# A change to a kernel

A Trainium2 kernel in Tile. Each change is traced through the code before it is run; then its result is given, and at the end why.

## The inputs

From the reference program:

~~~python
D_MODEL = 1024
BATCH = 1
SEQ = 256
DEPTH = 1
MLA_HEADS = 8
MLA_NOPE = 64
MLA_ROPE = 32
MLA_V = 64
MLA_QK = MLA_NOPE + MLA_ROPE
MLA_Q_RANK = 256
MLA_KV_RANK = 128
RET_HEADS = 4
RET_DK = 64
RET_DV = 128
CHUNK = 128
Q_BLOCK = 128
D_FF = 4 * D_MODEL
ROPE_BASE = 10000.0
EPS = 1e-5
MLA_WIDTH = MLA_HEADS * MLA_V
RET_WIDTH = RET_HEADS * RET_DV
MIX_WIDTH = MLA_WIDTH + RET_WIDTH
ALPHA = (2.0 * DEPTH) ** 0.25
BETA = (8.0 * DEPTH) ** -0.25
IN_SPLITS = (MLA_Q_RANK, MLA_KV_RANK, MLA_ROPE,
             RET_HEADS * RET_DK, RET_HEADS * RET_DK, RET_WIDTH, RET_WIDTH)
IN_WIDTH = sum(IN_SPLITS)
IN_OFFSETS = tuple(int(v) for v in np.cumsum(IN_SPLITS)[:-1])
N_META = 16
DN_HEADS = 4
DN_HEAD_DIM = 128
DN_WIDTH = DN_HEADS * DN_HEAD_DIM
DN_CONV = 4
DN_CHUNK = 64
SB_HEADS = 8
SB_HEAD_DIM = 64
SB_WIDTH = SB_HEADS * SB_HEAD_DIM
SB_BLOCK = 128
N_BRANCH = 2
IN_COLS = 4 * DN_WIDTH + 2 * DN_HEADS + 3 * SB_WIDTH + N_BRANCH * D_MODEL
COL_DN_V0 = 2 * DN_WIDTH
def setup_inputs(seed=0):
    out = dict(first_inputs(seed))
    for name, value in second_inputs(seed + 1).items():
        if name != "x":
            out[name + "_2"] = value
    return out
def setup_inputs(seed=0):
    import zlib
    import numpy as np
    out = dict(_drawn_inputs(seed))
    spreads = {}
    factors = {'b_ada': 5.507,
     'mla_q_norm': 8.0,
     'w_uq': 5.159,
     'mla_kv_norm': 8.0,
     'ret_gn_g': 8.0,
     'ret_gn_b': 33.669,
     'ln2_b': 2.765,
     'meta_tokens_2': 4.302,
     'b_gate_2': 8.0,
     'dn_a_log_2': 4.862,
     'dn_norm_g_2': 8.0,
     'ln1_b_2': 2.687,
     'router_group_b_2': 28.537,
     'router_expert_b_2': 32.023,
     'ln2_b_2': 2.852}
    for name, (base, spread) in spreads.items():
        noise = np.random.default_rng([zlib.crc32(name.encode()), seed]).standard_normal(out[name].shape)
        drawn = base * np.exp(spread * noise) if base else spread * noise
        out[name] = __import__('jax').numpy.asarray(drawn.astype(out[name].dtype))
    for name, factor in factors.items():
        out[name] = (out[name] * factor).astype(out[name].dtype)
    return out
~~~

## The kernel

This version passes the check below. Parts that the changes do not touch are left out, as marked.

~~~python
import math
from functools import partial
from itertools import chain, cycle
from contextlib import ExitStack, nullcontext
import numpy as np
import concourse.bass as bass
from concourse import mybir
F32 = mybir.dt.float32
F32R = mybir.dt.float32r
I32 = mybir.dt.int32
AF = mybir.ActivationFunctionType
ALU = mybir.AluOpType
AX = mybir.AxisListType
P = 128
D = 1024
KD = D // P
T = 256
META = 16
TM = T + META
NH = 8
DFF = 4096
NE = 32
FE = 256
CAP = 64
STATIC, TOP = 6, 2
NR = NE - STATIC
ZW = 2 * META + 3 * P
EPS = 1e-5
RMS_EPS = 1e-6
ALPHA = 2.0 ** 0.25
NEG = -1e30
PI = math.pi
IN_COLS = 5640
# ... lines 34 to 40 stand in the diff
COLS = {}
CONSTS = {}
def _pack(parts, table):
    off, out = 0, []
    for name, a in parts:
        table[name] = (off, a.shape[1])
        off += a.shape[1]
        out.append(a)
    return np.ascontiguousarray(np.concatenate(out, axis=1))
def shape_constants():
    f = np.float32
    i = np.arange(P)
    r, c = i[:, None], i[None, :]
    eye = (r == c).astype(f)
    inv16 = (10000.0 ** ((-np.arange(16, dtype=f) / f(16)).astype(np.float64))).astype(f)
# ... lines 56 to 117 left out
def layout(inp):
# ... lines 119 to 125 left out
    parts = [
# ... lines 127 to 137 left out
    out["cols"] = _pack(parts, COLS)
    rows = [a["ln_in_g"], a["ln_in_b"], a["ln1_g"][0], a["ln1_b"][0], a["ln2_g"][0], a["ln2_b"][0],
            a["ln_emb_g_2"], a["ln_emb_b_2"], a["ln1_g_2"][0], a["ln1_b_2"][0], a["ln2_g_2"][0], a["ln2_b_2"][0]]
# ... lines 141 to 161 left out
    kr = w[:, 384:416]
    krs = np.concatenate([kr[:, 16:], kr[:, :16]], 1)
    out["w_in"] = np.ascontiguousarray(np.concatenate(
        [w[:, 1440:1952], w[:, 0:384], kr, krs, kr, krs, w[:, 416:928]], axis=1)).reshape(KD, P, 1536)
# ... lines 166 to 168 left out
    for h in range(NH):
        nope, x1, x2 = w[:, h, :64], w[:, h, 64:80], w[:, h, 80:]
        heads += [nope, x1, x2, x2, x1] if h % 2 == 0 else [x1, x2, x2, x1, nope]
# ... lines 172 to 192 left out
class Core:
    def __init__(self, tc, es, ap, out, probe=None):
# ... lines 195 to 197 left out
        self.n, self.slots, self.cuts, self.wx = 0, -1, 0, None
        self.line = None
        self.cp = self.pool(es, "const")
        self.sm = self.pool(es, "small")
        self.pp = es.enter_context(self.tc.tile_pool(name="psum", bufs=1, space=bass.MemoryType.PSUM, reuse_waits="tile"))
        self.kp = self.pool(es, "keep")
    def pool(self, es, name, side=None):
        return es.enter_context(self.tc.tile_pool(name=name, bufs=1, side=side, reuse_waits="tile"))
    def psum(self, **streams):
        self.streams = {n: cycle(b) for n, b in streams.items()}
    def ps(self, name, ring="D"):
        self.n += 1
        return self.pp.tile([P, 512], F32, tag=f"bank{next(self.streams[ring])}", name=f"{name}_{self.n}", bufs=1)
    def work(self, shape, name, ring=None, dt=F32):
# ... lines 212 to 215 left out
        return sp.tile([P] + list(shape), dt, tag=f"ring{ring}", name=f"{name}_{self.n}", bufs=rings[ring])
    def keep(self, shape, name, bufs, dt=F32):
        self.n += 1
        return self.kp.tile([P] + list(shape), dt, tag=name, name=f"{name}_{self.n}", bufs=bufs)
    def small(self, n=8, dt=F32):
        self.n += 1
        return self.sm.tile([P, n], dt, tag=f"s{n}", name=f"s{n}_{self.n}", bufs=24 if n <= 8 else 64 // n)
    def col(self, name, i=0, n=1):
        o, _ = COLS[name]
# ... lines 225 to 231 left out
        self.nc.scalar.dma_start(self.cst, self.ap[name])
    def raw(self, n=2048):
        self.n += 1
        return self.rawp.tile([P, 2048], F32, tag="raw", name=f"raw_{self.n}", bufs=self.raw_slots)[:, :n]
    def load(self, src, kc, n):
        t = self.raw(kc * n)
        self.nc.sync.dma_start(t, src)
        return t.rearrange("p (k n) -> p k n", k=kc)
    def split(self, t, kc, n, pool=()):
        parts = []
        for i in range(-(-kc * n // 1024)):
            self.piece(parts, t, i, kc * n, i in pool)
        return self.pieces(parts, n)
    def piece(self, parts, t, i, size, pool):
        nc = self.nc
# ... lines 247 to 253 stand in the diff
        (nc.gpsimd if pool else nc.vector).tensor_tensor(l[:, :w], f, h[:, :w].bitcast(F32), op=ALU.subtract)
        parts.append((h, l))
    def pieces(self, parts, n):
        def get(k, cols):
            at = k * n + cols.start
            h, l = parts[at // 1024]
            o = at % 1024
            c = slice(o, o + cols.stop - cols.start)
            return h[:, c], l[:, c]
        return get
    def slab(self, src, kc, n):
        return self.split(self.load(src, kc, n), kc, n)
    def mm3(self, out, sh, sl, mh, ml, first, last):
        mm = self.nc.tensor.matmul
        mm(out, sh, mh, start=first, stop=False)
        mm(out, sh, ml, start=False, stop=False)
        return mm(out, sl, mh, start=False, stop=last)
    def mm(self, out, lhsT, rhs, first=True, last=True):
        with self.tc.issue_after(self.line) if self.line else nullcontext():
            i = self.nc.tensor.matmul(out, lhsT, rhs, start=first, stop=last).ins
# ... lines 274 to 276 left out
    def transpose(self, out, src):
        n = src.partition_size()
        with self.tc.issue_after(self.line) if self.line else nullcontext():
            i = self.nc.tensor.transpose(out, src, self.ident[:n, :n]).ins
# ... lines 281 to 289 left out
    def stats(self, src, rows=P, out=None):
        nc = self.nc
        self.n += 1
        st = self.sm.tile([P, 2, 6], F32, tag="bn", name=f"bn_{self.n}", bufs=4)
# ... lines 294 to 301 left out
    def norm(self, out, src, rows=P, scalar=False):
# ... lines 303 to 310 left out
    def spread(self, out, src, nm):
        nc = self.nc
        v, sq = self.small(), self.work([D], "sq", 2048, dt=mybir.dt.bfloat16)
        nc.scalar.activation(sq, src, AF.Square, bias=nm, accum_out=v[:, 0:1])
        nc.vector.tensor_scalar(v[:, 1:2], v[:, 0:1], 1.0 / D, EPS, op0=ALU.mult, op1=ALU.add)
        return nc.gpsimd.tensor_tensor(out, v[:, 1:2], self.mhalf[:, 0:1], op=ALU.pow).ins
# ... lines 317 to 325 left out
    def setup(self):
# ... lines 327 to 345 left out
        self.xh = [self.work([D], "xh", "xh") for t in range(2)]
        for t in range(2):
            self.norm(self.xh[t], self.xin[t])
# ... lines 349 to 396 left out
    def split_act(self, hi, lo, f):
        self.nc.vector.tensor_copy(hi, f)
        return self.nc.vector.tensor_tensor(lo, f, hi.bitcast(F32), op=ALU.subtract).ins
    def split_psum(self, hi, lo, p):
        self.nc.scalar.copy(hi, p)
        self.nc.vector.tensor_tensor(lo, p, hi.bitcast(F32), op=ALU.subtract)
# ... lines 403 to 406 left out
    def proj_in(self):
        nc, ap = self.nc, self.ap
        acc = [self.ps("acc", "acc") for _ in range(6)]
        self.hT = [self.keep([KD, TM], f"hT{s}", 1, dt=F32R) for s in "hl"]
        hh, hl = self.hT
        def modulated(k):
            wa = self.mod1(k) if k else self.wa
            pa = self.ps("ada")
            for half in range(2):
                for g in range(4):
                    kk = 2 * g + half
                    self.mm(pa[32 * g:32 * g + 32, :256], self.cact[:, kk:kk + 1].to_broadcast([P, 32]), wa[:, kk, :],
                            half == 0, half == 1)
            rows = self.work([256], "adarow")
            copied = nc.scalar.copy(rows, pa[:, :256]).ins
# ... lines 422 to 430 left out
            for t in range(2):
                self.transpose(px[:, t * P:(t + 1) * P], self.xh[t][:, k * P:(k + 1) * P])
            h = self.work([T], "hchunk")
            nc.vector.tensor_scalar(h, px[:, :T], a, b, op0=ALU.mult, op1=ALU.add)
            return copied, self.split_act(hh[:, k, :T], hl[:, k, :T], h)
# ... lines 436 to 439 left out
        for k in range(KD):
            if k < KD - 1:
                last = modulated(k + 1)
                nxt = weights(k + 1)
            for at, f in ((0, self.constants), (3, self.angles), (4, self.masks)):
                if k == at:
                    with self.tc.issue_after(last[0]), self.tc.issue_after(last[1]):
# ... lines 447 to 463 left out
    def first_mixers(self, qc, krp, rr, sg, res):
        nc, ap = self.nc, self.ap
        hh, hl = self.hT
        pk = self.ps("kr", "mla")
        self.mm(pk[:, :T], self.const("selk"), krp)
        kr = self.work([T], "krp")
        nc.scalar.copy(kr, pk[:, :T])
        rv = self.work([2, 512], "rv")
        pv = [self.ps("rv") for _ in range(2)]
# ... lines 473 to 484 left out
        psum = self.ps("ss", "ret")
# ... lines 486 to 495 left out
        diag = self.work([4, P], "rmsd")
        nc.vector.tensor_tensor(diag, self.ident[:, None, :].to_broadcast([P, 4, P]), v[:, 4:8, None].to_broadcast([P, 4, P]), op=ALU.mult)
        rs = self.ps("rb", "ret")
        self.mm(rs, self.ones, diag.rearrange("p i t -> p (i t)"))
        rs = rs.rearrange("p (j t) -> p j t", j=2)
        cn = qc
        for j in range(3):
            g = self.col("q_norm", j) if j < 2 else self.col("kv_norm")
            nc.vector.scalar_tensor_tensor(cn[:, j, :], qc[:, j, :], g, rs[:, j // 2, :], op0=ALU.mult, op1=ALU.mult)
        ch, cl = (self.work([3, T], f"cn{s}", dt=F32R) for s in "hl")
        self.split_act(ch, cl, cn)
        self.mT = [self.work([2, 4, T], f"mT{s}", dt=F32R) for s in "ar"]
        vt = self.work([2, 512], "vt")
        gt1 = self.work([D], "gt", "gt")
        ret = self.retention(rr, rv, sg)
        ada = chain(self.gate_row(gt1, 0), self.mod2())
        heads = [self.mla(i, uq, ukv, ch, cl, kr, vt) for i in range(NH // 2)]
        for i in range(NH // 2 + 2):
            for j in (i, i - 1, i - 2):
                if 0 <= j < NH // 2:
                    next(heads[j], None)
                    next(ada, None)
                    if i > 1:
# ... lines 519 to 532 stand in the diff
    def mla(self, i, uq, ukv, ch, cl, kr, vt):
        nc = self.nc
        scale = 96.0 ** -0.5
        pq = self.ps("q", "mla")
        for j in range(2):
            for k in range(2):
                b = slice((2 * i + j) * P, (2 * i + j + 1) * P)
                self.mm3(pq[:, j * T:(j + 1) * T], *uq(k, b), ch[:, k, :], cl[:, k, :], k == 0, k == 1)
        pk = self.ps("kn", "mla")
        b = slice(i * P, (i + 1) * P)
        self.mm3(pk[:, :T], *ukv(0, b), ch[:, 2, :], cl[:, 2, :], True, True)
        qq, kk = self.work([2, T], "qq"), self.work([2, T], "kk")
        lo, hi = slice(0, 64), slice(64, P)
        for j, (no, ro) in enumerate(((lo, hi), (hi, lo))):
# ... lines 547 to 553 stand in the diff
            z = pz[j]
            self.mm(z[:, :P], qq[:, j, :P], kk[:, j, :P], True, False)
            self.mm(z[:, :P], self.identr, self.amask, False, True)
            self.mm(z[:, P:3 * P], qq[:, j, P:], kk[:, j, :], True, False)
            self.mm(z[:, 2 * P:3 * P], self.identr, self.amask, False, True)
        p = self.work([2, 3 * P], "p")
        m, sums = self.small(), self.small()
        for j in range(2):
            nc.vector.reduce_max(m[:, 2 * j:2 * j + 1], pz[j][:, :P], axis=AX.X)
            nc.vector.reduce_max(m[:, 2 * j + 1:2 * j + 2], pz[j][:, P:3 * P], axis=AX.X)
        nc.vector.tensor_scalar(m[:, :4], m[:, :4], -scale, None, op0=ALU.mult)
        for j in range(2):
            for t, c in enumerate((slice(0, P), slice(P, 3 * P))):
                e = 2 * j + t
                nc.scalar.activation(p[:, j, c], pz[j][:, c], AF.Exp, bias=m[:, e:e + 1], scale=scale,
                                     accum_out=sums[:, e:e + 1])
        r = self.small()
        nc.vector.reciprocal(r[:, :4], sums[:, :4])
# ... lines 572 to 578 stand in the diff
            pt = self.ps("pt", "mla")
            for n in range(3):
                self.transpose(pt[:, n * P:(n + 1) * P], p[:, j, n * P:(n + 1) * P])
            if j:
                nc.scalar.copy(pT[:, j, :], pt[:, :3 * P])
            else:
                nc.vector.tensor_copy(pT[:, j, :], pt[:, :3 * P])
        po = self.ps("o", "mla")
        for c in range(2):
            for j in range(2):
                h = 2 * i + j
                o = po[64 * j:64 * j + 64, :T]
                if c == 0:
                    self.mm(o, vt[:, 0, h * 64:(h + 1) * 64], pT[:, j, :T], True, False)
                else:
                    self.mm(o[:, P:], vt[:, 1, h * 64:(h + 1) * 64], pT[:, j, T:], False, True)
        self.split_psum(self.mT[0][:, 0, i, :], self.mT[0][:, 1, i, :], po[:, :T])
    def retention(self, rr, rv, sg):
# ... lines 597 to 610 left out
        for h in range(4):
            rows = slice(64 * (h % 2), 64 * (h % 2) + 64)
            q, k = rot[rows, h // 2, :], rot[rows, 2 + h // 2, :]
            pz = self.ps("rs", "ret")
# ... lines 615 to 622 left out
        on = [self.work([4, P], "on", "ret") for _ in range(2)]
        for t in range(2):
            po = self.ps("ro", "ret")
# ... lines 626 to 631 left out
            bs = self.sm.tile([P, 4, 6], F32, tag="rbn", name=f"rbn_{self.n}", bufs=2)
            mv = self.sm.tile([P, 4, 2], F32, tag="rmv", name=f"rmv_{self.n}", bufs=2)
# ... lines 634 to 672 left out
        rows = self.work([512], "gtrow", "ada")
        nc.vector.tensor_tensor(rows, pa, br, op=ALU.add)
# ... lines 675 to 689 left out
        rows = self.work([512], "gtrow", "ada")
        nc.vector.tensor_tensor(rows, pa, br, op=ALU.add)
# ... lines 692 to 694 left out
            self.mm(pg, self.ident[:, 64 + 32 * i:65 + 32 * i].to_broadcast([P, P]), rows)
            c = self.gain[:, i * 512:(i + 1) * 512]
            nc.vector.scalar_tensor_tensor(c, pg, 1.0, c, op0=ALU.add, op1=ALU.mult)
        pt = self.ps("mod2t")
        for j in range(4):
            self.transpose(pt[:, j * P:(j + 1) * P], rows[:, j * P:(j + 1) * P])
        v = pt.rearrange("p (j g r) -> p g j r", j=4, g=4)[:, :, :, 0]
        b = self.small()
        r = lambda a: a.rearrange("p (g j) -> p g j", g=2)
        nc.vector.scalar_tensor_tensor(r(b), v[:, 2:4], 1.0, r(self.col("ln1_b", 0, KD)), op0=ALU.add, op1=ALU.mult)
        nc.vector.tensor_tensor(r(b), r(b), v[:, 0:2], op=ALU.add)
        pt = self.ps("mod2b")
        self.transpose(pt[:KD, :P], b)
        self.shift = self.work([P], "shift", "ada")[:KD]
        nc.scalar.copy(self.shift, pt[:KD, :P])
# ... lines 710 to 722 stand in the diff
            k = 2 * j + i
            for nh in halves:
                n = slice(nh * 512, (nh + 1) * 512)
                self.mm3(py[nh], mT[k][0][:, s], mT[k][1][:, s], *w(i, n), first and i == 0, last and i == 1)
    def attend_out(self, gt1, res):
        nc, ap = self.nc, self.ap
        mT = [[m[:, s, k, :] for s in range(2)] for m in self.mT for k in range(4)]
        py = [[self.ps("y", "acc") for _ in range(2)] for _ in range(2)]
        slab = lambda j: self.slab(ap["w_out"][j], 2, D)
        for j in range(2, 4):
            w = slab(j)
            for t in range(2):
                self.out_part(py[t], mT, t, w, j, j == 2, False)
        ws = [slab(j) for j in range(2)]
        self.hT = [self.keep([KD, TM], f"hT{s}", 1, dt=F32R) for s in "hl"]
        self.rs = self.cp.tile([P, KD], F32, name="rs")
        ys, diag = [], []
        for t in range(2):
            s = self.small()
            for nh in range(2):
# ... lines 743 to 745 left out
                self.gated(res[t], n, py[t][nh], gt1, s[:, nh:nh + 1])
            nc.vector.tensor_scalar(s[:, 2:3], s[:, 0:1], s[:, 1:2], -1.0 / D, op0=ALU.add, op1=ALU.mult)
            ys.append(self.work([D], "x"))
            nc.vector.scalar_tensor_tensor(ys[t], res[t], s[:, 2:3], self.gain, op0=ALU.add, op1=ALU.mult)
            self.spread(self.rs[:, t:t + 1], res[t], s[:, 2:3])
            diag.append(self.diagonal(self.rs[:, t:t + 1])[0])
            nc.vector.tensor_tensor(self.rs[:, 2 + t:3 + t], s[:, 2:3], self.rs[:, t:t + 1], op=ALU.mult)
        gt2 = self.work([D], "gt", "gt")
        gate = self.gate_row(gt2, 1)
        for _ in range(4):
            next(gate)
        px = self.biased(self.shift)
        for t in range(2):
            self.features(t, px[t], ys[t], diag[t])
        for _ in gate:
            pass
        for t in range(2):
            nc.scalar.activation(res[t], res[t], AF.Identity, bias=self.rs[:, 2 + t:3 + t], scale=self.rs[:, t:t + 1])
        self.xh = res
        return gt2
    def gated(self, res, n, p, gate, total):
# ... lines 767 to 769 left out
        nc.vector.scalar_tensor_tensor(res[:, n], r, 1.0, res[:, n], op0=ALU.mult, op1=ALU.add, accum_out=total)
    def feed_forward(self, gt2):
# ... lines 772 to 774 left out
        acc = [[self.ps("ff", "acc") for _ in range(2)] for _ in range(2)]
        nf = DFF // 256
        hidden = {}
        def first(n):
            w = self.split(load(n), KD, 256)
# ... lines 780 to 785 left out
            sq = self.work([512], "ffs")
            nc.vector.tensor_tensor(sq, r, r, op=ALU.mult)
            h, l = (self.work([2, T], f"ff{s}", dt=F32R) for s in "hl")
            sqv = sq.rearrange("p (b t) -> p b t", b=2)
            hidden[n] = h, l
            return self.split_act(h, l, sqv)
        def second(i, w, t):
            h, l = hidden[i]
            s = slice(t * P, (t + 1) * P)
            for nh in range(2):
                n = slice(nh * 512, (nh + 1) * 512)
                for b in range(2):
                    self.mm3(acc[t][nh], h[:, b, s], l[:, b, s], *w(b, n), i == 0 and b == 0, i == nf - 1 and b == 1)
        def weights(i):
            return self.slab(ap["w_ff2"][i], 2, D)
# ... lines 801 to 810 stand in the diff
            if 0 < i < nf - 1:
                w = weights(i - 1)
                for t in range(2):
                    second(i - 1, w, t)
        ws = [weights(i) for i in (nf - 2, nf - 1)]
        g2, b2, ge = self.row(4, "rowg"), self.row(5, "rowb"), self.row(6, "rowe")
        brow = self.work([P], "brow", 1024)
        nc.sync.dma_start(brow[:KD], ap["rows"][7:8, :].rearrange("o (k p) -> (o k) p", k=KD))
        raw = [self.load(ap["w_in2"][10 + c], KD, 256) for c in range(2)]
        parts = [[], []]
        cut = iter([(i, j) for i in range(2) for j in range(2)])
# ... lines 822 to 828 stand in the diff
        g, b = self.col("emb_g", 0, KD), self.col("emb_b", 0, KD)
        hm = self.work([KD, 32], "hm", 1024)
        m = hm[:, :, :META]
        nc.gpsimd.memset(hm[:, :, META:], 0.0)
        nc.vector.tensor_tensor(m, self.metah, g[:, :, None].to_broadcast(sh), op=ALU.mult)
        nc.vector.tensor_tensor(m, m, b[:, :, None].to_broadcast(sh), op=ALU.add)
# ... lines 835 to 841 stand in the diff
            s = self.small()
            for nh in range(2):
                n = slice(nh * 512, (nh + 1) * 512)
                self.gated(res[t], n, acc[t][nh], gt2, s[:, nh:nh + 1])
            nc.vector.tensor_scalar(s[:, 2:3], s[:, 0:1], s[:, 1:2], -1.0 / D, op0=ALU.add, op1=ALU.mult)
# ... lines 847 to 861 stand in the diff
        self.pv = [self.ps("sbv", "acc") for _ in range(2)]
        self.pm = [self.ps("sbvm", "acc") for _ in range(2)]
        for t in range(2):
            self.features(t, px[t], xh[t], diag[t], META)
            if t:
                for c in range(2):
                    for j in range(2):
                        for g in range(4):
                            self.mm(self.pm[c][32 * g:32 * g + 32, :T], hm[:, 4 * j + g, :], raw[c][:, 4 * j + g, :], j == 0, j == 1)
            s = slice(META + t * P, META + (t + 1) * P)
            for c in range(2):
                for k in range(KD):
                    self.mm3(self.pv[c][:, t * T:(t + 1) * T], hh[:, k, s], hl[:, k, s], *w[c](k, slice(0, 256)), k == 0, k == KD - 1)
    def biased(self, rows):
        px = [[self.ps("fT") for _ in range(2)] for _ in range(2)]
# ... lines 877 to 880 left out
    def diagonal(self, r):
        diag = self.work([P], "diag", 1024)
        return diag, self.nc.gpsimd.tensor_tensor(diag, self.ident, r.to_broadcast([P, P]), op=ALU.mult).ins
    def features(self, t, px, y, diag, off=0):
        s = slice(off + t * P, off + (t + 1) * P)
        for i in range(2):
            for j in range(4):
                k = 4 * i + j
                self.mm(px[i][:, j * P:(j + 1) * P], y[:, k * P:(k + 1) * P], diag, False, j == 3)
            h, l = (a[:, 4 * i:4 * i + 4, s] for a in self.hT)
            self.split_psum(h, l, px[i].rearrange("p (k t) -> p k t", k=4))
    def embed(self):
# ... lines 893 to 904 left out
        def logits():
# ... lines 906 to 910 left out
        return logits
    def weights2(self, c, pool=()):
        return self.split(self.load(self.ap["w_in2"][c // 256], KD, 256), KD, 256, pool)
    def project(self, w, out, n=slice(0, TM)):
        last = None
        for last in self.products(w, out, n):
            pass
        return last
    def products(self, w, out, n=slice(0, TM)):
        hh, hl = self.hT
        for b in range(2):
            for k in range(KD):
                i = self.mm3(out[b], *w(k, slice(b * P, (b + 1) * P)), hh[:, k, n], hl[:, k, n], k == 0, k == KD - 1)
                if k % FILL == FILL - 1:
                    yield i.ins
    def delta_inputs(self, chains):
        nc = self.nc
        self.y = {}
        logits = self.embed()
        steps = (next(c) for n in range(2) for c in chains)
        self.sv, self.part = self.work([2, 512], "sbv"), self.work([512], "vpart", "O")
        for c in range(2):
            cs = slice(256 * c, 256 * c + 256)
            nc.vector.tensor_copy(self.part[:, cs], self.pm[c][:, :T])
# ... lines 935 to 941 stand in the diff
                with self.tc.issue_after(last):
                    ba = logits()
            xp = self.work([2, TM + 3], "xp", "xp")
            nc.gpsimd.memset(xp[:, :, :3], 0.0)
            for b in range(2):
                nc.scalar.copy(xp[:, b, 3:], pd[b][:, :TM])
# ... lines 948 to 954 stand in the diff
                self.y["kvq"[(2 * i + b) // 4], (2 * i + b) % 4] = y
        gates = self.delta_gates(*ba)
        next(gates)
        return gates
    def delta_gates(self, wba, logits):
        nc = self.nc
        x, a = self.small(32)[:, :27], self.small(16)[:, :9]
        nc.gpsimd.memset(x, 0.0)
        nc.gpsimd.memset(a, 0.0)
        for t in range(2):
            o, c = logits[t], slice(4 * t, 4 * t + 4)
            nc.vector.tensor_tensor(a[:, c], o[:, 4:8], self.smallrow[:, 4:8], op=ALU.add)
            nc.vector.tensor_scalar(x[:, c], o[:, :4], -1.0, None, op0=ALU.mult)
            nc.gpsimd.tensor_copy(x[:, 18 + 4 * t:22 + 4 * t], self.smallrow[:, 0:4])
        yield
# ... lines 970 to 1001 left out
    def inverse(self, N, rows, heads, terms, ring, Y=None):
# ... lines 1003 to 1042 left out
    def delta_meta(self, q):
# ... lines 1044 to 1068 left out
        pd = self.ps("dm", "dn")
        self.mm(pd[:R, 0:1], bd, g)
        self.mm(pd[:R, 1:2], self.const("last16")[:R, :R], g)
        self.mm(pd[:R, 64:128], g.to_broadcast([R, R]), bd)
        self.mm(pd[:R, 128:192], knT, knT)
        yield
        d, kd = self.small(), self.small()
        nc.vector.tensor_copy(d[:R, 0:2], pd[:R, 0:2])
# ... lines 1077 to 1079 left out
        nc.vector.tensor_scalar(E, pd[:R, 64:128], d[:R, 0:1], 0.0, op0=ALU.subtract, op1=ALU.min)
        nc.scalar.activation(E, E, AF.Exp)
        nc.vector.tensor_tensor(E, E, bd, op=ALU.mult)
        nc.vector.scalar_tensor_tensor(N[:, 0, :], pd[:R, 128:192], beta, E, op0=ALU.mult, op1=ALU.mult)
# ... lines 1084 to 1098 left out
    def delta_chunk(self, c, q):
# ... lines 1100 to 1131 left out
        d, ed, ned, edl, kd = (self.small()[:, :4] for _ in range(5))
        nc.vector.tensor_copy(d, pc[:, :4])
        last = v4(pr)[:, :, P - 1]
        nc.scalar.activation(ed, d, AF.Exp)
        nc.vector.tensor_scalar(ned, ed, -1.0, None, op0=ALU.mult)
        nc.scalar.activation(edl, last, AF.Exp)
        nc.vector.tensor_tensor(kd, last, d, op=ALU.subtract)
# ... lines 1139 to 1145 left out
        pkk, pkq = self.ps("kk", "dn"), self.ps("kq", "dn")
# ... lines 1147 to 1222 left out
    def other_inputs(self):
        nc, ap = self.nc, self.ap
        real = slice(META, TM)
        self.sq_, self.sk = self.work([4, T], "sbq"), self.work([4, TM], "sbk")
        for i in range(2):
            p = self.ps("sbq")
            yield from self.products(self.weights2(1536 + 256 * i), [p[:, :T], p[:, T:]], real)
            nc.scalar.mul(self.sq_[:, 2 * i:2 * i + 2, :], p.rearrange("p (b t) -> p b t", b=2), 0.125)
        for i in range(2):
            p = [self.ps("sbk") for _ in range(2)]
            yield from self.products(self.weights2(2048 + 256 * i), [a[:, :TM] for a in p])
            for b in range(2):
                nc.scalar.copy(self.sk[:, 2 * i + b, :], p[b][:, :TM])
        self.sz = self.work([4, T], "sz")
        for i in range(2):
            p = self.ps("sz")
            yield from self.products(self.weights2(3072 + 256 * i), [p[:, :T], p[:, T:]], real)
# ... lines 1240 to 1246 left out
    def stick(self):
# ... lines 1248 to 1251 left out
        def logits(h):
# ... lines 1253 to 1267 left out
        def turn(h):
# ... lines 1269 to 1289 left out
        for h in range(NH + 1):
            if h < NH:
                logits(h)
            if h:
                turn(h - 1)
# ... lines 1295 to 1309 left out
    def second_mixers(self):
# ... lines 1311 to 1320 left out
        self.psum(dn="234501", D="67")
        self.zmask = self.work([P], "zmaskr", 512, dt=F32R)
        nc.scalar.copy(self.zmask, self.const("zmask"))
        nc.scalar.copy(self.strict, self.cst3[:, CONSTS["strict"][0]:CONSTS["strict"][0] + P])
        nc.scalar.copy(self.onesr, self.ones)
        fill = self.other_inputs()
        next(fill)
        next(gates)
        next(fill)
        self.router()
        self.run_steps(chains, fill, 2)
        self.psum(dn="234", sb="501", D="67")
        self.od, self.os = self.work([4, T], "od", "o"), self.work([4, T], "os", "o")
        self.gate = {}
        self.run_steps([self.delta_steps(q), self.stick()], chain(*(self.gates(i) for i in range(4))), 1)
        b = self.row(7, "rowb")
        nc.scalar.mul(b, b, ALPHA)
# ... lines 1338 to 1345 stand in the diff
                if next(c, self) is self:
                    chains.remove(c)
                for _ in range(n):
                    next(fill, None)
        for _ in fill:
            pass
    def delta_steps(self, q):
        yield from self.delta_step(0, q[0], q[2])
        yield from self.delta_step(1, q[1], q[0])
    def gates(self, i):
        pg = self.ps("gate")
        yield from self.products(self.weights2(3584 + 256 * i), [pg[:, :T], pg[:, T:]], slice(META, TM))
        g = self.work([2, T], "gate", "T")
        for b in range(2):
            self.nc.scalar.activation(g[:, b, :], pg[:, b * T:(b + 1) * T], AF.Sigmoid, bias=self.col("b_gate", b * KD + i))
        self.gate[i] = g
    def branches(self):
# ... lines 1363 to 1371 left out
        for j in range(4):
            for i in range(2 * j, 2 * j + 2):
                if i not in self.gate:
                    for _ in self.gates(i):
                        pass
# ... lines 1377 to 1393 left out
    def mix_out(self):
        nc, ap = self.nc, self.ap
        res = self.xh
        mT = self.mT
        py = [[self.ps("y", "acc") for _ in range(2)] for _ in range(2)]
# ... lines 1399 to 1401 left out
                self.out_part(py[t], mT, t, w, j, j == 0, False)
        ws = [self.slab(ap["w_out2"][j], 2, D) for j in range(2, 4)]
        self.route_tiles()
        hr = [self.work([KD, P], "hr", "o") for _ in range(2)]
        pl = self.ps("logits", "gu")
        pl = [pl[:, 64 * t:64 * t + 36] for t in range(2)]
        def turn(t, i):
            px = self.ps("hT")
            for j in range(4):
                k = 4 * i + j
                self.transpose(px[:, j * P:(j + 1) * P], res[t][:, k * P:(k + 1) * P])
            self.turned = nc.scalar.copy(hr[t][:, 4 * i:4 * i + 4, :], px.rearrange("p (k t) -> p k t", k=4)).ins
        def logits(t, i):
            for k in range(4 * i, 4 * i + 4):
                self.mm(pl[t], hr[t][:, k, :], self.wr[:, k, :], k == 0, k == KD - 1)
# ... lines 1417 to 1424 stand in the diff
                for j in range(2, 4):
                    for f, *a in between.get((t, nh, j), ()):
                        f(*a)
                    self.out_part(py[t], mT, t, ws[j - 2], j, False, j == 3, [nh])
                nc.vector.tensor_tensor(res[t][:, n], res[t][:, n], py[t][nh], op=ALU.add)
        logits(1, 0)
        turn(1, 1)
        self.counts(0)
        self.places(0)
        logits(1, 1)
        norm(1)
        return res, pl
    def router(self):
        nc = self.nc
        sh = [P, KD, 36]
# ... lines 1440 to 1451 left out
    def route_tiles(self):
# ... lines 1453 to 1455 left out
        self.lg, self.oh, self.sl, self.chosen = (two(f[:, i:j]) for i, j in ((0, 72), (72, 80), (80, 96), (96, 112)))
# ... lines 1457 to 1459 left out
    def choose(self, t, pl):
        nc = self.nc
        tt, red = nc.vector.tensor_tensor, nc.vector.tensor_reduce
        lg, oh, sl = self.lg[:, t, :], self.oh[:, t, :], self.sl[:, t, :]
        nc.vector.scalar_tensor_tensor(lg, pl, self.rs[:, 6 + t:7 + t], self.smallrow[:, 8:44], op0=ALU.mult, op1=ALU.add)
        def rank(r, l, n):
            d = self.differ[:, :n * n]
            m = d.rearrange("p (i j) -> p i j", i=n)
            tt(m, l[:, None, :].to_broadcast([P, n, n]), l[:, :, None].to_broadcast([P, n, n]), op=ALU.subtract)
            tt(d, d, self.const(f"before{n}"), op=ALU.is_gt)
            red(r, m, axis=AX.X, op=ALU.add)
        rank(oh, lg[:, 0:4], 4)
        nc.vector.tensor_scalar(oh, oh, 0.0, None, op0=ALU.is_equal)
        ge = lambda a: a.rearrange("p (g e) -> p g e", g=4)
        group = oh[:, :, None].to_broadcast([P, 4, 8])
        tt(ge(self.el), ge(lg[:, 4:36]), group, op=ALU.mult)
        red(sl, self.el.rearrange("p (g e) -> p e g", g=4), axis=AX.X, op=ALU.add)
        rank(self.rk, sl, 8)
        nc.vector.tensor_scalar(self.chosen[:, t, :], self.rk, 1.5, None, op0=ALU.is_lt)
        return tt(ge(self.mask[:, t, :]), group, self.chosen[:, t, None, :].to_broadcast([P, 4, 8]), op=ALU.mult).ins
# ... lines 1480 to 1489 left out
    def weigh(self):
# ... lines 1491 to 1496 left out
        s = self.work([6, 2], "rs")
        mx, sm, m1, s2, w1 = (s[:, i, :] for i in range(5))
        ge, ce = mk(4), mk(8)
        red(mx, lg[:, :, 0:4], axis=AX.X, op=ALU.max)
        tt(ge, lg[:, :, 0:4], b3(mx, 4), op=ALU.subtract)
        nc.scalar.activation(ge, ge, AF.Exp)
        red(sm, ge, axis=AX.X, op=ALU.add)
# ... lines 1504 to 1506 left out
        tt(ce, ce, self.chosen, op=ALU.mult)
# ... lines 1508 to 1566 left out
                    self.transpose(pt[:NR, t * P:(t + 1) * P], self.comb[:, t, STATIC:])
            turned = self.work([2, P], "turned", "turned")[:NR]
            nc.vector.tensor_copy(turned, pt[:NR, :T].rearrange("p (t n) -> p t n", t=2))
            yield
            pr = self.ps("ranked")
            for t in range(2):
                self.mm(pr[:, 32 * t:32 * t + NR], turned[:, t, :], perm)
            nc.vector.tensor_copy(out, pr[:, 0:64].rearrange("p (t n) -> p t n", t=2)[:, :, 0:NR])
            if out is not comb:
                yield
        self.pick2 = self.picks(comb, NR)
        yield
    def moe(self, xh, pl):
        nc, ap = self.nc, self.ap
        hh, hl = self.hm = [self.keep([2, D], f"hT{s}", 1, dt=F32R) for s in "hl"]
# ... lines 1582 to 1588 stand in the diff
        last = self.choose(1, pl[1])
        self.counts(1)
        with self.tc.issue_after(last):
            low(nc.vector, 1, half[0])
        passes, first = self.passes(), []
        for t in range(2):
            if t:
                self.places(t)
            first.append(self.select(passes[:2], t))
        with self.tc.issue_after(last):
            low(nc.vector, 1, half[1])
        acc = [[self.ps("moe", "acc") for _ in range(2)] for _ in range(2)]
        rows = []
        for n in half:
            rows.append([self.work([512], f"row{x}", 2048) for x in "gb"])
            for r, x in enumerate(rows[-1]):
                nc.sync.dma_start(x, ap["rows"][8 + r:9 + r, n].to_broadcast([P, 512]))
        def residual(nh):
            n, (g, b) = half[nh], rows[nh]
            with self.tc.issue_after(self.turned):
                for x in xh:
                    nc.vector.scalar_tensor_tensor(x[:, n], x[:, n], ALPHA, g, op0=ALU.mult, op1=ALU.mult)
                    nc.vector.scalar_tensor_tensor(x[:, n], b, ALPHA, x[:, n], op0=ALU.mult, op1=ALU.add)
        self.ordered = True
        self.experts(passes, acc, self.add_half(xh, acc), first, self.ranking(), residual)
        self.ordered, self.line = False, None
        self.last_norm(xh)
        self.overflow(xh)
    def passes(self):
        at = lambda e: (lambda: slice(e, e + 1))
# ... lines 1619 to 1630 left out
    def experts(self, passes, acc, done, first=None, ranking=None, residual=None, eng=None):
        n = len(passes)
        x, pg, at = [], {}, {}
        gathers = self.gathers(passes, x, first)
        g = lambda: next(gathers, None)
        for _ in range(4):
            g()
        r = (lambda: next(ranking, None)) if ranking else (lambda: None)
# ... lines 1639 to 1645 left out
        for p in range(n):
# ... lines 1647 to 1649 left out
            elif p == 1:
                res = [partial(residual, nh) for nh in range(2)] if residual else [lambda: None] * 2
                between, after = {1: [res[0], g], 3: [g, g], 5: [g, g, res[1]], 7: [r]}, [g, g, r]
# ... lines 1653 to 1665 left out
        _, dn, _ = self.expert_weights(None, at[p], eng)
# ... lines 1667 to 1670 left out
    def expert_weights(self, experts, before, eng=None):
        ap, g, d, at = self.ap, None, None, None
# ... lines 1673 to 1685 left out
    def expert_slot(self, dt=F32):
        self.slots += 1
        at = self.slots % (EXP_SLOTS + self.raw_slots + MORE_SLOTS) - EXP_SLOTS
        if 0 <= at < self.raw_slots:
            return self.raw()
        pool, n = (self.ep, EXP_SLOTS) if at < 0 else (self.ex, MORE_SLOTS)
        return pool.tile([P, 2048], dt, tag="expert", name=f"expert_{self.slots}", bufs=n)
# ... lines 1693 to 1696 left out
    def select(self, passes, t):
        p = self.work([T], "P", "P", dt=F32R)
        for i, (_, place, width, *_) in enumerate(passes):
# ... lines 1700 to 1704 left out
    def gathers(self, passes, out, first=None):
# ... lines 1706 to 1710 left out
        for q, group in enumerate(groups):
            pl = first if first and q == 0 else places(group)
# ... lines 1713 to 1718 left out
            for i in range(4):
                px = self.ps("xT")
                for j in range(2):
                    k = 2 * i + j
                    o = px[:, j * T:j * T + cols]
                    for t in range(2):
                        self.mm(o, hh[:, t, k * P:(k + 1) * P], pl[t][:, :cols], t == 0, False)
                        self.mm(o, hl[:, t, k * P:(k + 1) * P], pl[t][:, :cols], False, t == 1)
                    g, b = self.col("ln1_g2", k), self.col("ln1_b2", k)
                    if j:
                        self.turned = nc.vector.tensor_scalar(xT[:, k, :cols], o, g, b, op0=ALU.mult, op1=ALU.add).ins
# ... lines 1730 to 1732 left out
            rest = self.turns(group, x, pl)
# ... lines 1734 to 1737 left out
    def turns(self, group, x, pl):
        nc = self.nc
        for i, (_, _, width, picked, np_, c0) in enumerate(group):
# ... lines 1741 to 1744 left out
            self.mm(pt[:, 0:wd], pl[0][:, s], pick[:, 0, :], True, False)
            self.mm(pt[:, 0:wd], pl[1][:, s], pick[:, 1, :], False, True)
# ... lines 1747 to 1767 left out
    def hidden(self, pg):
# ... lines 1769 to 1776 left out
        self.turned = nc.vector.tensor_copy(aT, pa[:, :T].rearrange("p (j s) -> p j s", j=2)).ins
# ... lines 1778 to 1780 left out
        py = self.ps("dn")
# ... lines 1782 to 1786 left out
    def weighted(self, py, w):
        nc = self.nc
        yh, yl = (self.work([512], f"y{s}", dt=F32R) for s in "hl")
        nc.scalar.mul(yh, py, w[:, 0:1])
        nc.vector.scalar_tensor_tensor(yl, py, w[:, 0:1], yh.bitcast(F32), op0=ALU.mult, op1=ALU.subtract)
        return yh, yl
    def scatter(self, PT, y, nh, acc, first, last):
        yh, yl = y
        for a in (yh, yl):
            for t in range(2):
                self.mm(acc[t][nh], PT[:, 1 - t, :], a, first and a is yh, last and a is yl)
    def add_half(self, res, acc):
        def add(nh):
            n = slice(nh * 512, (nh + 1) * 512)
            for t in range(2):
                self.nc.vector.scalar_tensor_tensor(res[t][:, n], acc[t][nh], 1.0, res[t][:, n], op0=ALU.mult, op1=ALU.add,
                                                    accum_out=self.sums[t][:, nh:nh + 1])
        return add
    def overflow(self, res):
# ... lines 1806 to 1809 left out
        with tc.If(n > CAP):
# ... lines 1811 to 1821 left out
            for r in range(-(-(T - CAP // 2) // CAP)):
                if r:
                    nc.vector.tensor_scalar(place, place, -float(CAP), None, op0=ALU.add)
                with tc.For_i(0, NE // 4) as p:
                    acc = [[self.ps("ov", "acc") for _ in range(2)] for _ in range(2)]
# ... lines 1827 to 1829 left out
                    self.experts(passes, acc, self.add_half(res, acc), eng=nc.gpsimd)
# ... lines 1831 to 1834 left out
            self.last_norm(res)
    def last_norm(self, res):
# ... lines 1837 to 1844 left out
        for t in range(2):
            s = self.sums[t]
            nc.vector.tensor_scalar(s[:, 2:3], s[:, 0:1], s[:, 1:2], -1.0 / D, op0=ALU.add, op1=ALU.mult)
            nc.scalar.activation(sq, res[t], AF.Square, bias=s[:, 2:3], accum_out=s[:, 3:4])
        for t in range(2):
            s = self.sums[t]
            nc.vector.scalar_tensor_tensor(x[:, t, :], res[t], s[:, 2:3], g, op0=ALU.add, op1=ALU.mult)
# ... lines 1852 to 1858 left out
    def run(self):
        with ExitStack() as es:
            self.rawp, self.raw_slots = self.pool(es, "raw"), 3
            with ExitStack() as e:
                self.wp = self.pool(e, "weight")
                with ExitStack() as e1:
                    self.wx = self.pool(e1, "weight1")
# ... lines 1866 to 1868 left out
                    parts = self.proj_in()
                    res = self.residuals(0, self.xh)
                    next(res)
                    self.psum(mla="2345", ret="01", D="67")
                    gt1 = self.first_mixers(*parts, res)
                    self.psum(acc="0167", D="2345")
                    self.streams["dn"] = self.streams["acc"]
                    gt2 = self.attend_out(gt1, self.xh)
                    self.feed_forward(gt2)
                self.wx = None
# ... lines 1879 to 1888 left out
                xh, pl = self.mix_out()
            self.rings, self.sp = RINGS_3, self.pool(es, "work3")
            self.ex = self.pool(es, "more")
            self.moe(xh, pl)
# ... lines 1893 to 1909 left out
~~~

## The check

Each version is built for the chip and then run in the instruction-level simulator with its race detector on. The run must end, and the outputs must be finite and agree with the reference within bounds. A version can fail by a data race, a semaphore race, a deadlock, NaN or inf, wrong values, a read of memory that it has not written, or a refusal by the build. The simulator fills memory that was never written with NaN and refuses most reads of bytes that still belong to an earlier tile. Tile gives a tile its slot at its first write; tiles of one tag take their slots in the order in which the code first writes them, while other ready work may be reordered; a deadlock over slots is found when the kernel is built.

## Change 1, to the kernel above

~~~diff
--- before.py
+++ after.py
@@ -34,7 +34,7 @@
 RINGS_1 = {8192: 2, 6688: 1, 4096: 5, 3072: 6, 2048: 5, 1024: 6, "xh": 2, "gt": 2, "trig": 1, "ada": 3, "ret": 6}
 RINGS_3 = {8192: 2, 2048: 4, 1024: 2, "P": 2, "PT": 4, "pick": 2, "turned": 2, 512: 16}
 EXP_SLOTS, MORE_SLOTS = 11, 4
-SPLITS = 4
+SPLITS, MORE_SPLITS = 4, 2
 FILL = 1
 RINGS_2 = {"T": 9, "o": 2}
 RINGS_M = {"P": 10, 6464: 1, "y": 12, "xp": 2, "O": 4, "S": 2, 512: 9, 1024: 1, 2048: 1, 4096: 3, 4352: 1, "u": 6}
@@ -247,7 +247,8 @@
         w = min(1024, size - 1024 * i)
         self.n += 1
         self.cuts += 1
-        wp, bufs = (self.wx, 1) if self.wx and self.cuts % (SPLITS + 1) == 0 else (self.wp, SPLITS)
+        more = self.wx and self.cuts % (SPLITS + MORE_SPLITS) < MORE_SPLITS
+        wp, bufs = (self.wx, MORE_SPLITS) if more else (self.wp, SPLITS)
         h, l = (wp.tile([P, 1024], F32R, tag=x, name=f"{x}_{self.n}", bufs=bufs) for x in ("hi", "lo"))
         f = t.rearrange("p k n -> p (k n)")[:, 1024 * i:1024 * i + w]
         nc.scalar.copy(h[:, :w], f)
@@ -519,14 +520,15 @@
                         next(ada, None)
                     if i:
                         next(ret, None)
+            if 0 < i <= 4:
+                with self.tc.issue_after(self.normed):
+                    next(res)
             if i == 1:
                 for t in range(2):
                     pv = self.ps("vt", "ret")
                     s = slice(t * P, (t + 1) * P)
                     self.mm3(pv, ch[:, 2, s], cl[:, 2, s], *ukv(0, slice(512, 1024)), True, True)
                     nc.scalar.copy(vt[:, t, :], pv)
-        with self.tc.issue_after(self.copied):
-            next(res)
         for _ in chain(ret, ada):
             pass
         return gt1
@@ -547,7 +549,7 @@
             nc.scalar.copy(qq[no, j, :], pq[no, j * T:(j + 1) * T])
             nc.vector.tensor_tensor(qq[ro, j, :], pq[ro, j * T:(j + 1) * T], self.trig[ro, 0, :], op=ALU.mult)
             nc.scalar.copy(kk[no, j, :], pk[no, :T])
-            self.copied = nc.gpsimd.tensor_copy(kk[ro, j, :], kr[ro]).ins
+            nc.gpsimd.tensor_copy(kk[ro, j, :], kr[ro])
         yield
         pz = [self.ps("s", "mla") for _ in range(2)]
         for j in range(2):
@@ -572,7 +574,7 @@
         for j in range(2):
             for t, c in enumerate((slice(0, P), slice(P, 3 * P))):
                 e = 2 * j + t
-                nc.vector.tensor_scalar(p[:, j, c], p[:, j, c], r[:, e:e + 1], None, op0=ALU.mult)
+                self.normed = nc.vector.tensor_scalar(p[:, j, c], p[:, j, c], r[:, e:e + 1], None, op0=ALU.mult).ins
         yield
         pT = self.work([2, 3 * P], "pT")
         for j in range(2):
@@ -710,13 +712,12 @@
     def residuals(self, row, xh, ring=None):
         nc = self.nc
         g, b = self.row(row, "rowg", ring), self.row(row + 1, "rowb", ring)
-        nc.scalar.mul(g, g, ALPHA)
-        nc.scalar.mul(b, b, ALPHA)
         yield
         for x in xh:
-            nc.gpsimd.tensor_tensor(x, x, g, op=ALU.mult)
-            nc.gpsimd.tensor_tensor(x, x, b, op=ALU.add)
-        yield
+            nc.vector.scalar_tensor_tensor(x, x, ALPHA, g, op0=ALU.mult, op1=ALU.mult)
+            yield
+            nc.vector.scalar_tensor_tensor(x, b, ALPHA, x, op0=ALU.mult, op1=ALU.add)
+            yield
     def out_part(self, py, mT, t, w, j, first, last, halves=(0, 1)):
         s = slice(t * P, (t + 1) * P)
         for i in range(2):
@@ -801,10 +802,13 @@
         meta = self.meta_tokens()
         for i in range(nf):
             last = first(i)
-            if i == 2:
+            if i == 1:
                 res = self.xh
-                for _ in self.residuals(2, res):
-                    pass
+                rows = self.residuals(2, res)
+                next(rows)
+            if 1 < i < 6:
+                with self.tc.issue_after(last):
+                    next(rows)
             if i in (4, 5):
                 with self.tc.issue_after(last):
                     next(meta)
@@ -822,7 +826,7 @@
         def split(after=None):
             i, j = next(cut)
             with self.tc.issue_after(after) if after else nullcontext():
-                self.piece(parts[i], raw[i], j, 2048, True)
+                self.piece(parts[i], raw[i], j, 2048, False)
         self.hT = [self.keep([KD, TM], f"hT{s}", 1, dt=F32R) for s in "hl"]
         hh, hl = self.hT
         sh = [P, KD, META]
@@ -835,7 +839,8 @@
         self.split_act(hh[:, :, :META], hl[:, :, :META], m)
         xh = [self.keep([D], "xh", 2) for t in range(2)]
         self.re, diag = self.rs[:, 4:6], {}
-        split()
+        for _ in range(2):
+            split()
         for t in range(2):
             for i in range(2):
                 second(nf - 2 + i, ws[i], t)
@@ -847,15 +852,15 @@
             x2 = self.work([D], "x")
             nc.vector.scalar_tensor_tensor(x2, res[t], s[:, 2:3], g2, op0=ALU.add, op1=ALU.mult)
             rs = self.small()
-            last = self.spread(rs[:, 0:1], res[t], s[:, 2:3])
-            split(last)
+            self.spread(rs[:, 0:1], res[t], s[:, 2:3])
             nc.vector.scalar_tensor_tensor(x2, x2, rs[:, 0:1], b2, op0=ALU.mult, op1=ALU.add, accum_out=s[:, 3:4])
             nc.vector.tensor_scalar(s[:, 4:5], s[:, 3:4], -1.0 / D, None, op0=ALU.mult)
-            nc.vector.scalar_tensor_tensor(xh[t], x2, s[:, 4:5], ge, op0=ALU.add, op1=ALU.mult)
+            last = nc.vector.scalar_tensor_tensor(xh[t], x2, s[:, 4:5], ge, op0=ALU.add, op1=ALU.mult).ins
             self.spread(self.re[:, t:t + 1], x2, s[:, 4:5])
-            diag[t], last = self.diagonal(self.re[:, t:t + 1])
+            diag[t], _ = self.diagonal(self.re[:, t:t + 1])
             if t == 0:
-                split(last)
+                for _ in range(2):
+                    split(last)
         self.xh = xh
         w = [self.pieces(parts[i], 256) for i in range(2)]
         px = self.biased(brow[:KD])
@@ -935,7 +940,7 @@
             nc.scalar.copy(self.sv[:, :, cs], self.pv[c].rearrange("p (t n) -> p t n", t=2))
         for i in range(6):
             pd = [self.ps("dn") for _ in range(2)]
-            for last in self.products(self.weights2(256 * i, (1,)), [p[:, :TM] for p in pd]):
+            for last in self.products(self.weights2(256 * i), [p[:, :TM] for p in pd]):
                 if i > 3:
                     next(steps, None)
             if i == 0:
@@ -948,7 +953,7 @@
                 y = self.work([TM], "y", "y")
                 chan = (2 * i + b + 4) % 12
                 tap = lambda j: self.col("conv", 12 * j + chan)
-                nc.vector.tensor_scalar(y, xp[:, b, :TM], tap(0), None, op0=ALU.mult)
+                nc.scalar.mul(y, xp[:, b, :TM], tap(0))
                 for j in range(1, 4):
                     nc.vector.scalar_tensor_tensor(y, xp[:, b, j:j + TM], tap(j), y, op0=ALU.mult, op1=ALU.add)
                 nc.scalar.activation(y, y, AF.Silu)
@@ -1338,8 +1343,7 @@
         for t in range(2):
             r = self.small()[:, 0:1]
             nc.vector.tensor_scalar(r, self.re[:, t:t + 1], ALPHA, None, op0=ALU.mult)
-            nc.scalar.mul(self.xh[t], self.xh[t], r)
-            nc.gpsimd.tensor_tensor(self.xh[t], self.xh[t], b, op=ALU.add)
+            nc.vector.scalar_tensor_tensor(self.xh[t], self.xh[t], r, b, op0=ALU.mult, op1=ALU.add)
     def run_steps(self, chains, fill, n=1):
         while chains:
             for c in list(chains):
@@ -1417,8 +1421,10 @@
         def norm(t):
             mean, r = self.stats(res[t], out=self.rs[:, 6 + t:7 + t])
             nc.vector.tensor_scalar(res[t], res[t], mean, r, op0=ALU.subtract, op1=ALU.mult)
+        def chosen():
+            self.last = self.choose(0, pl[0])
         between = {(1, 0, 3): [(turn, 0, 0)], (1, 1, 2): [(turn, 0, 1), (norm, 0)],
-                   (1, 1, 3): [(logits, 0, 0), (logits, 0, 1), (self.choose, 0, pl[0]), (turn, 1, 0)]}
+                   (1, 1, 3): [(logits, 0, 0), (logits, 0, 1), (chosen,), (turn, 1, 0)]}
         for t in range(2):
             for nh in range(2):
                 n = slice(nh * 512, (nh + 1) * 512)
@@ -1582,7 +1588,8 @@
         low = lambda eng, t, n: eng.tensor_tensor(hl[:, t, n], xh[t][:, n], hh[:, t, n].bitcast(F32), op=ALU.subtract)
         half = [slice(nh * 512, (nh + 1) * 512) for nh in range(2)]
         nc.scalar.copy(hh[:, 0], xh[0])
-        low(nc.gpsimd, 0, slice(0, D))
+        with self.tc.issue_after(self.last):
+            low(nc.vector, 0, slice(0, D))
         with self.tc.issue_after(self.turned):
             for n in half:
                 nc.scalar.copy(hh[:, 1, n], xh[1][:, n])
~~~

### Trace

1. Hunks in diff order.
 - Constants: `MORE_SPLITS = 2`.
 - `piece`: pool choice is now `cuts % 6 < 2`, so `weight1` has 2 `hi` and 2 `lo` slots instead of 1 each.
 - `first_mixers`: four `next(res)` calls at i = 1..4 behind `self.normed`, replacing one behind `self.copied`.
 - `mla`: `self.copied` goes and `self.normed` comes.
 - `residuals`: two fused Vector operations per tile, five yields in all.
 - `feed_forward`: rows start at i = 1, with operations at i = 2..5. The splits move to Vector, two before the last products and two at t = 0.
 - `delta_inputs`: second piece on Vector, first conv tap on Scalar.
 - `second_mixers`: fused scale and add.
 - `mix_out`: `chosen` stores `self.last`.
 - `moe`: `low` of tile 0 on Vector behind `self.last`.

2. Slot rotation. `self.cuts` is 0 at the start and is incremented before the test. Cut 1 gives 1 < 2, so `wx`; cuts 2-5 go to `wp`; 6 and 7 to `wx`; 8-11 to `wp`; 12 and 13 to `wx`. Cut 7 takes cut 1's slot, cut 8 takes cut 2's, cut 12 takes cut 6's. Every reuse is six cuts back, against five before. With `wx` None, `more` is None and `wp` has its 4 slots as before. The pieces in `wx` are read by the end of `feed_forward`, before `e1` closes.

3. Is there space for 8192 more bytes per partition? A layer 1 sum follows.
 - `RINGS_1`: 16384 + 6688 + 20480 + 18432 + 10240 + 6144 = 78368. Adding xh 8192, gt 8192, trig (taken as [3, T]) 3072, ada 6144 and ret 12288 gives 116256.
 - raw 24576, `wp` 32768, `wx` 16384, keep (hT 17408, xh 8192) 25600. Total 215584 plus const and small.
 - The Trainium skill's SBUF page gives about 208 KiB = 212992 after the DMA scratch, so this looks over.

4. That count is tested against the last phase of the passing code.
 - `RINGS_3`: 16384 + 8192 + 2048 + P 2048 + PT 4096 (four of [2, P]) + turned 2048 + 4096 (sixteen of [2, 32] at most) + pick 4928 (two of [2, 2 * P + 2 * NR]) = 43840.
 - raw 24576, expert slots 11 + 4 of 8192 = 122880, keep 25600. Total 216064 plus pick, the router pool, const and small.
 - This passes, so 212992 is not the limit the builder applies here. The common const, small and keep pools cancel, and layer 1 now lies 1312 bytes or more below a phase that fits. The `trig` shape and the opening of the expert pool are in left-out lines. This closes on the printed numbers, though it remains the thinnest margin.

5. Generator counts in `first_mixers`. `run` calls `next(res)` once, reaching the first yield. The loop is i = 0..5 and the condition holds at 1, 2, 3, 4: x0 multiply, x0 add, x1 multiply, x1 add, each ending at a yield. No StopIteration arises and nothing is left undone before `attend_out`.

6. Does `self.normed` exist at i = 1? At i = 0 head 0 runs to its first yield. At i = 1 head 1 does its first part and head 0 its second, which sets `self.normed`; the residual follows in the same trip. At i = 4 head 3's second part sets it last. The name is bound each time.

7. Can the later release of row `b` block a slot? Before, both rows waited on head 3's `kk` copy; now `b` waits on head 3's normalisation at i = 4. That chain needs banks 2-5, `qq`, `kk` (2048 ring) and `p` (3072 ring). `rv` is allocated and `vt` is written before it, at i = 1. Head 3's first part already needed head 0's third part to free an `mla` bank, hence `vt`, so `vt` could not have depended on the rows' release before either. Retention uses banks 0 and 1, and the printed head chain reads nothing from it. No cycle shows; the middle of `retention` is left out.

8. Values. `scalar_tensor_tensor(x, x, ALPHA, g, mult, mult)` gives x·ALPHA·g, and `(x, b, ALPHA, x, mult, add)` gives b·ALPHA + x. The sum equals the old x·(ALPHA g) + ALPHA b. All operands are full SBUF tiles and the exact in-place output has its input's pattern. Tile tracks the older transposes that read `xh`.

9. `feed_forward` rows: `next(rows)` at i = 1, then i = 2, 3, 4, 5 make the four operations, each after `last`, a Vector instruction returned by `split_act`. `res` is complete well before `gated` reads it in the final loop.

10. Final splits: could they deadlock? Let `ws` be cuts c+1..c+4. The two early splits are c+5 and c+6, filling six slots. Their slots belonged to cuts c-1 and c, weights already consumed in the loop. At t = 0 cuts c+7 and c+8 need the slots of c+1 and c+2, both `ws[0]`, whose last readers are the t = 1 `second` calls written later. Those matmuls read `hidden`, `ws` and acc[1] banks only; nothing in them reads a new split. The Vector subtracts are tied behind `last`, the t = 0 `xh` write, which does not need t = 1. Tile may schedule the matmuls while the copies wait. The old code had the same kind of wait with five slots, and the six-cut distance gives exactly enough room.

11. The iterator `cut` has 4 entries: 2 early and 2 at t = 0, giving (0,0), (0,1), (1,0), (1,1). Both `parts` lists hold two pieces before `self.pieces` is used. `diag[t], _` unpacks the pair that `diagonal` returns, and the new `last` is an `.ins`.

12. Engine legality. `scalar.mul(y, xp[...], tap(0))` takes a [P,1] multiplier, the form `weighted` also uses; x' = x·scale is what ScalarE computes. The later taps on Vector wait through Tile. The Vector subtract in `piece` has two fp32 SBUF inputs starting at partition 0.

13. `second_mixers`: `b` is scaled by ALPHA, r = re·ALPHA, and xh·r + b is the former pair fused. `r` is written on Vector just before, as a pointer scalar. A same-engine read needs a semaphore, and Tile generates them.

14. `between` entry `(chosen,)` unpacks to f with no arguments. It runs at t = 1, nh = 1, j = 3, so `self.last` is set before `mix_out` returns and before `moe` reads it. The `low` on Vector reads `hh[:, 0]` from the Scalar copy and `xh[0]`, normalised earlier by `norm(0)`; `choose(0)` does not depend on this `low`, so no cycle forms.

15. Removed names: every printed use of `self.copied` is gone, and `weights2` without a pool argument has default `()`.

16. Weighing: no printed line gives a fault. The riskiest access is the write of cut c+7 into `ws[0]`'s slot, closed by the t = 1 `second` calls needing nothing from it. The space of the wider `weight1` pool is second, closed by the larger last phase. The forecast is a pass, with residual doubt over space and unseen ring users.

Verdict before the run: it passes the check (chance of passing: 85 in 100).

### Result

The version deadlocked.

~~~text
DeadlockException: Deadlock detected!
Tile vt_126_873 (needed by I-1007, InstTensorCopy from kernel.py::531) is waiting for a slot of tag 'ring4096' of pool 'work1' (bufs=5); all of that tag's slots are held by rowb_100_752, rowg_99_750, rr_97_744, rv_103_758, sg_98_745.
Tile rs_162_1046 (needed by I-1047, InstMatmult from kernel.py::274) is waiting for a slot of tag 'bank0' of pool 'psum' (bufs=1); all of that tag's slots are held by vt_155_1003.
Tile rs_164_1052 (needed by I-1053, InstMatmult from kernel.py::274) is waiting for a slot of tag 'bank1' of pool 'psum' (bufs=1); all of that tag's slots are held by vt_156_1008.
Tile s_225_1331 (needed by I-1336, InstMatmult from kernel.py::274) is waiting for a slot of tag 'bank4' of pool 'psum' (bufs=1); all of that tag's slots are held by pt_213_1290.
Tile mod2t_220_1317 (needed by I-1318, InstMatmult from kernel.py::281) is waiting for a slot of tag 'bank6' of pool 'psum' (bufs=1); all of that tag's slots are held by gtb_218_1311.
Tile hi_252_1479 (needed by I-1481, InstTensorCopy from kernel.py::254) is waiting for a slot of tag 'hi' of pool 'weight1' (bufs=2); all of that tag's slots are held by hi_243_1401, hi_244_1405.
Tile raw_275_1590 (needed by I-1591, InstDMACopy from kernel.py::238) is waiting for a slot of tag 'raw' of pool 'raw' (bufs=3); all of that tag's slots are held by raw_251_1477, raw_273_1578, raw_274_1584.
If the tiles on a line above must be live at the same time, raise bufs= for their tag or give some of them another tag.
  line 1912, in kernel: with tile.TileContext(nc) as tc:
~~~

## Trying a fix

All five slots of `ring4096` are held by `rowb_100`, `rowg_99`, `rr_97`, `rv_103` and `sg_98`, so `vt_126` has none. Likely only the rows can free one, as `rs_162` and `rs_164` wait on banks 0 and 1, held by the products that `vt` must copy. Banks `2345` rotate from `kr`: head 0's `o` takes bank 3 and reads `vt`, and head 2's first `s` takes bank 3 next. The change puts the last read of `rowg` at i = 3, behind head 2's normalisation, and that of `rowb` at i = 4, behind head 3's. Both need `vt`: a cycle. Step 7 errs: head 3's first part takes banks 4 and 5 and needs only head 0's `pt`, so `self.copied` was free of `vt`. A repair must finish the row reads behind heads 0 and 1; a sixth slot would cost 4096 bytes.

~~~diff
--- before.py
+++ after.py
@@ -521,7 +521,8 @@
                     if i:
                         next(ret, None)
-            if 0 < i <= 4:
+            if 0 < i < 3:
                 with self.tc.issue_after(self.normed):
-                    next(res)
+                    for _ in range(2):
+                        next(res)
             if i == 1:
                 for t in range(2):
~~~

Two operations at i = 1 and two at i = 2 still make four, so both tiles are finished and the generator never ends early. Heads 0 and 1 normalise from banks 3 and 4 before any `o` is needed, so both rows are released without `vt`, and `vt` then frees banks 0 and 1. No space is added. The doubt is a second fault behind this one: the six-slot split rotation, left-out ring users, or the wider `weight1` pool. Chance of passing: 76 in 100.

The patched version passed the check.

The run confirms that finishing the row reads at i = 2 breaks the cycle, and that no second fault fails the check; the patched version was not run on a chip. It cures the fault and gives up the spread over four trips. "head 2's first `s` takes bank 3" is false: the first takes bank 2, the second bank 3. "needs only head 0's `pt`" omits head 1's `s` in bank 4. "A repair must finish the row reads behind heads 0 and 1" is too strict: the earlier edge behind head 3's `kk` copy did not depend on `vt` either. The claim about retention rested on left-out lines.

## Why change 1 failed

The rule comes from the message and from the statement of the check: a tile gets its slot at its first write, and where all slots of its tag are held it waits for the last use of a holder. An ordering edge on that last use must not lead back to the waiting tile when no other holder can free its slot without that tile. Before the change, the edge behind `self.copied` ended at a copy that does not depend on `vt`, through data or through slots, and that protected the rows.

On a chip. The build stops while the instructions are being ordered, so no program exists and nothing reaches a chip.

The trace in hindsight. Step 7 asked the right question and closed it falsely: "Head 3's first part already needed head 0's third part to free an `mla` bank, hence `vt`". The bank cycle was never written out. It would have shown that head 0's third part ends with the one tile that reads `vt`, and that head 3's first part does not take that tile's bank.

The step also never counted the five `ring4096` tiles, and followed `rowb` at i = 4 although `rowg` at i = 3 already closes the cycle. It noted that retention uses banks 0 and 1, but not that `pv` occupies them while waiting for `vt`. Step 5's trip counts recount correctly, and so do step 3's additions. Step 16 then said falsely that "no printed line gives a fault" and ranked the split slots and the space as the main risks; the patched version passed with both left as they were.

To carry over. When an ordering edge delays the last read of tiles in a full ring, list the ring's holders and the next tile that needs a slot, then follow what the instruction named by the edge waits for, through data and through slots, to see whether it depends on that tile. Here the slots to follow were the PSUM banks.
